# A change to a kernel

A Trainium2 kernel in raw Bass. Each change is traced through the code before it is run; then its result is given, and at the end why.

## The inputs

From the reference program:

~~~python
D_MODEL = 1024
BATCH = 1
SEQ = 128
DEPTH = 2
DEC_BATCH = 1
DEC_SEQ = 128
PAST_LEN = 128
GRID_W = 64
N_LAYERS_A = (DEPTH + 1) // 2
N_LAYERS_B = DEPTH // 2
A_HEADS = 8
A_DQK = 128
A_DV = 256
A_QK = A_HEADS * A_DQK
A_VW = A_HEADS * A_DV
A_IN_COLS = 2 * A_QK + 2 * A_VW + 4 * A_HEADS
A_CONV = 5
A_CHUNK = 64
B_CONV = 31
D_FF = 3584
N_EXPERTS = 8
TOP_K = 2
EPS = 1e-6
POS_THETA = 10000.0
kernel_name = 'hybrid_mlstm_conformer_diffusion_step'
_drawn_inputs = setup_inputs
def setup_inputs(seed: int = 0) -> dict:
    key = jax.random.key(seed)
    ks = jax.random.split(key, 32)
    nrm = lambda k, shape, s: jax.random.normal(k, shape, jnp.float32) * s
    gain = lambda k, shape: 1.0 + nrm(k, shape, 0.02)
    D = D_MODEL
    return {
        'x_prompt': nrm(ks[0], (BATCH, SEQ, D), 1.0),
        'x_sample': nrm(ks[1], (DEC_BATCH, DEC_SEQ, D), 1.0),
        'state_C': nrm(ks[2], (DEC_BATCH, N_LAYERS_A, 2, A_HEADS, A_DQK, A_DV), 0.5),
        'state_n': nrm(ks[3], (DEC_BATCH, N_LAYERS_A, 2, A_HEADS, A_DQK), 0.5),
        'state_m': nrm(ks[4], (DEC_BATCH, N_LAYERS_A, 2, A_HEADS), 1.0),
        'c': nrm(ks[5], (DEC_BATCH, D), 1.0),
        'c_ctx': nrm(ks[6], (D,), 1.0),
        'w_ada': nrm(ks[7], (DEPTH, D, 6 * D), 0.5 * D ** -0.5),
        'b_ada': nrm(ks[8], (DEPTH, 6 * D), 0.02),
        'norm_mix': gain(ks[9], (DEPTH, D)),
        'norm_ffn': gain(ks[10], (DEPTH, D)),
        'a_w_in': nrm(ks[11], (N_LAYERS_A, D, A_IN_COLS), D ** -0.5),
        'a_w_conv': nrm(ks[12], (N_LAYERS_A, A_CONV, 2 * A_QK), A_CONV ** -0.5),
        'a_b_gate': jnp.array([0.0, 3.0, 0.0, 3.0], jnp.float32)[None, :, None]
                    + nrm(ks[13], (N_LAYERS_A, 4, A_HEADS), 0.1),
        'a_gn': gain(ks[14], (N_LAYERS_A, A_VW)),
        'a_w_out': nrm(ks[15], (N_LAYERS_A, A_VW, D), A_VW ** -0.5),
        'b_w_pw1': nrm(ks[16], (N_LAYERS_B, D, 2 * D), D ** -0.5),
        'b_w_dw': nrm(ks[17], (N_LAYERS_B, B_CONV, D), B_CONV ** -0.5),
        'b_b_dw': nrm(ks[18], (N_LAYERS_B, D), 0.02),
        'b_norm': gain(ks[19], (N_LAYERS_B, D)),
        'b_w_pw2': nrm(ks[20], (N_LAYERS_B, D, D), D ** -0.5),
        'ff_w1': nrm(ks[21], (N_LAYERS_A, D, 2 * D_FF), D ** -0.5),
        'ff_w2': nrm(ks[22], (N_LAYERS_A, D_FF, D), D_FF ** -0.5),
        'moe_router': nrm(ks[23], (N_LAYERS_B, D, N_EXPERTS), D ** -0.5),
        'moe_w1': nrm(ks[24], (N_LAYERS_B, N_EXPERTS, D, 2 * D_FF), D ** -0.5),
        'moe_w2': nrm(ks[25], (N_LAYERS_B, N_EXPERTS, D_FF, D), D_FF ** -0.5),
        'norm_out': gain(ks[26], (D,)),
    }
def setup_inputs(seed=0):
    import zlib
    import numpy as np
    out = dict(_drawn_inputs(seed))
    spreads = {}
    factors = {'state_C': 4.525,
     'state_n': 8.0,
     'state_m': 6.698,
     'norm_ffn': 4.118,
     'a_gn': 6.973,
     'b_b_dw': 8.0,
     'b_norm': 6.695,
     'norm_out': 2.791}
    for name, (base, spread) in spreads.items():
        noise = np.random.default_rng([zlib.crc32(name.encode()), seed]).standard_normal(out[name].shape)
        drawn = base * np.exp(spread * noise) if base else spread * noise
        out[name] = __import__('jax').numpy.asarray(drawn.astype(out[name].dtype))
    for name, factor in factors.items():
        out[name] = (out[name] * factor).astype(out[name].dtype)
    return out
~~~

## The kernel

This version passes the check below. Parts that the changes do not touch are left out, as marked.

~~~python
import numpy as np
import concourse.bass as bass
from concourse import mybir
from contextlib import ExitStack
P = 128
D = 1024
KD = D // P
G = 2
T = G * P
HEADS = 8
DV = 256
DVA = DV + 1
# ... lines 13 to 15 left out
EXPERTS = 8
# ... lines 17 to 19 left out
Q_SCALE = float(P) ** -0.5
ROWS = 32 * (DIR - 1) + HEADS
BIG = 1e30
SLOTS = 7
STAGE = 3072
MIX = 2048
ADA_STAGES = 2 * 6 * D // 256
# ... lines 27 to 49 left out
for _q in range(GROUPS):
    EXPERT_ROWS += [("gate", _q, _k, 0) for _k in range(KD)] + [("up", _q, _k, 0) for _k in range(KD)]
    if _q:
        EXPERT_ROWS += [("down", _q - 1, _c, _h) for _c in range(GC) for _h in range(2)]
EXPERT_ROWS += [("down", GROUPS - 1, _c, _h) for _c in range(GC) for _h in range(2)]
# ... lines 55 to 62 stand in the diff
W_BUFS = 4
FF_CUTS = 2 * FC
FRONT = CUT * ROW // P
def behind(row):
    return min(row // CUT + W_BUFS, CUTS)
# ... lines 68 to 80 left out
C_MASK = 2 * P
C_DESC = C_MASK + DIR * P
C_EPS = C_DESC + G * EXPERTS
C_TRI = C_EPS + 1
C_IOTA = C_TRI + P
# ... lines 86 to 92 stand in the diff
    ALU = mybir.AluOpType
    ACT = mybir.ActivationFunctionType
    X = mybir.AxisListType.X
    ctx = ExitStack()
    with ctx:
        def sb(name, *shape):
            return ctx.enter_context(nc.sbuf_tensor(name, list(shape), f32))
        def sem(name):
            return ctx.enter_context(nc.semaphore(name))
        ring = sb("ring", P, SLOTS, STAGE)
        x = sb("x", P, G, D)
        xn = sb("xn", P, G, D)
        hT = sb("hT", P, KD, T)
        gate_b = sb("gate_b", P, G * D)
        so = sb("so", P, 2 * HEADS, T)
# ... lines 108 to 117 left out
        ss = sb("ss", P, G)
        rstd = sb("rstd", P, G)
        lnv = sb("lnv", P, G)
        small = sb("small", P, 16)
        root = sb("root", P, 4, G)
        f32r = mybir.dt.float32r
# ... lines 124 to 129 stand in the diff
            n = int(np.prod(shape))
            a = work[0:rows, at[0]:at[0] + n]
            at[0] += n
            assert at[0] <= WORK
            if len(shape) == 1:
                return a
            names = "abcd"[:len(shape)]
            return a.rearrange(f"p ({' '.join(names)}) -> p {' '.join(names)}",
                               **{k: v for k, v in zip(names, shape)})
        qkT = carve(2 * HEADS, T)
# ... lines 140 to 158 left out
        ca = carve(2, 2, T)
        eq = carve(2, 2, T)
# ... lines 161 to 163 left out
        fe = carve(2, T)
        fd = carve(T)
        pad31 = carve(KD, G, P + B_TAPS - 1)
        cv = carve(KD, T)
        odd = carve(T)
        z = carve(KD, T)
        ez = carve(KD, T)
        sqb = carve(2, T)
        rb = carve(T)
        assert at[0] <= WORK
        at[0] = 0
        work = so[:, :, :].rearrange("p c t -> p (c t)")
        ff_th = carve(2, T)
# ... lines 177 to 195 stand in the diff
        work = hT[:, :, :].rearrange("p k t -> p (k t)")
        gain_out = work[:, 0:D]
        th = carve(ROW)
        sg = carve(ROW)
        hid_tok = carve(ROW)
# ... lines 201 to 209 stand in the diff
        mask = cst[:, C_MASK:C_MASK + DIR * P].rearrange("p (d t) -> p d t", d=DIR)
        desc = cst[:, C_DESC:C_DESC + G * EXPERTS].rearrange("p (g e) -> p g e", g=G)
        eps = cst[:, C_EPS:C_EPS + 1]
        tri = cst[:, C_TRI:C_TRI + P]
        iota = cst[:, C_IOTA:C_IOTA + P]
        htok = xn
        first.close()
        def part(name, *shape):
            return ctx.enter_context(nc.sbuf_tensor(name, list(shape), f32r))
        w_hi, w_lo = part("w_hi", P, W_BUFS, CUT * ROW), part("w_lo", P, W_BUFS, CUT * ROW)
        hg = part("hg", P, 2, KD, P)
        hg_hi, hg_lo = hg[:, 0, :, :], hg[:, 1, :, :]
        hid = part("hid", P, 4, ROW)
        hid_hi, hid_lo = hid[:, 0:2, :], hid[:, 2:4, :]
        hT_hi = hg[:, :, :, :].rearrange("p a k t -> p (a k t)").rearrange("p (k t) -> p k t", t=T)
        hT_lo = [hid[:, 2:4, :].rearrange("p a (k t) -> p (a k) t", t=T), part("hT_lo", P, KD // 2, T)[:, :, :]]
# ... lines 226 to 232 stand in the diff
        stage_used = sem("stage_used")
        cond_exp, cond_ready = sem("cond_exp"), sem("cond_ready")
        dve_chain, act_chain = sem("dve_chain"), sem("act_chain")
        x_ready, ss_ready, rstd_ready, hs_squared = sem("x_ready"), sem("ss_ready"), sem("rstd_ready"), sem("hs_squared")
        xn0_ready, xn1_ready, turned = sem("xn0_ready"), sem("xn1_ready"), sem("turned")
        hT0_ready, hT1_ready = sem("hT0_ready"), sem("hT1_ready")
        mod_ready = sem("mod_ready")
        gates_psum, gate_raw, gate_abs, gate_ln = sem("gates_psum"), sem("gate_raw"), sem("gate_abs"), sem("gate_ln")
        gate_M, gate_exps, nat_ready, cols_psum, cols_ready = (sem("gate_M"), sem("gate_exps"), sem("nat_ready"),
                                                               sem("cols_psum"), sem("cols_ready"))
        memsets = sem("memsets")
        proj_out, conv_done, qk_exp, qk_done, so_ready = (sem("proj_out"), sem("conv_done"), sem("qk_exp"),
                                                          sem("qk_done"), sem("so_ready"))
        front, tmp_ready, p_ready, s_ready, kw_ready = (sem("front"), sem("tmp_ready"), sem("p_ready"),
                                                        sem("s_ready"), sem("kw_ready"))
        num_done, qc_used, num_used, hn_ready = sem("num_done"), sem("qc_used"), sem("num_used"), sem("hn_ready")
        c0_in = [sem("c0_in0"), sem("c0_in1")]
        c_stored = [sem("c_stored0"), sem("c_stored1")]
        m_stored, m_ready, y_stored = sem("m_stored"), sem("m_ready"), sem("y_stored")
        hT_back, og_ready = sem("hT_back"), sem("og_ready")
        gateb_psum, gateb_ready = sem("gateb_psum"), sem("gateb_ready")
        u_done, e_done, act_done = sem("u_done"), sem("e_done"), sem("act_done")
        glu_exp, glu_done, cv_ready, sq_ready, ssq_done = (sem("glu_exp"), sem("glu_done"), sem("cv_ready"),
                                                           sem("sq_ready"), sem("ssq_done"))
        rb_ready, z_ready, ez_ready, zs_ready = sem("rb_ready"), sem("z_ready"), sem("ez_ready"), sem("zs_ready")
        route_psum, route_gap, route_exp = sem("route_psum"), sem("route_gap"), sem("route_exp")
# ... lines 259 to 267 stand in the diff
        block = ctx.enter_context(nc.Block())
        def slot(n):
            return n % SLOTS
        def ada_stage(a):
# ... lines 272 to 280 left out
        def _(sp):
            def load(src, base, count, width, first=0):
                def one(n, row, j):
                    sp.wait_ge(stage_used, n - SLOTS + 1)
                    sp.dma_start(ring[:, slot(base + j), 0:width],
                                 src[bass.ds(row, 1), :, :].rearrange("o p n -> (o p) n")
                                 ).then_inc(loaded[slot(base + j)], 16)
                turns = count // SLOTS
                if turns > 1:
                    with sp.Fori(0, turns) as i:
# ... lines 291 to 297 left out
            for n in range(SLOTS):
                if n == 2:
                    sp.dma_start(x[:, :, :], x_in).then_inc(x_in_s, 16)
                    sp.dma_start(gate[:, 1, :], pos).then_inc(pos_in, 16)
                    sp.dma_start(cst[:, :], consts).then_inc(cst_in, 16)
                sp.dma_start(ring[:, n, 0:MIX], mix[n]).then_inc(loaded[n], 16)
# ... lines 304 to 306 left out
            def expert_stage(m, row, j):
                sp.dma_start(ring[:, slot(ST_MOE + j), :], moe[bass.ds(row, 1), :, :].rearrange("o p n -> (o p) n")
                             ).then_inc(loaded[slot(ST_MOE + j)], 16)
# ... lines 310 to 312 left out
            with sp.Fori(1, (EXPERTS - 1) * FC // SLOTS) as i:
# ... lines 314 to 316 left out
            sp.wait_ge(plan_ready, 1)
            items = sp.value_load(plan[0:1, 7:8], min_val=1, max_val=1 + OVER)
            with sp.Fori(0, items) as k:
                e = sp.value_load(plan[0:1, bass.ds(k + 1, 1)], min_val=0, max_val=EXPERTS - 1)
                with sp.Fori(0, FC // SLOTS) as i:
                    for j in range(SLOTS):
                        sp.wait_ge(split_ready, k * CUTS + i * (2 * SLOTS)
                                   + (FF_CUTS + (EXPERTS - 1) * CUTS + 2 * (j - SLOTS + 1)))
# ... lines 325 to 342 stand in the diff
            def link(ins):
                n_chain[0] += 1
                ins.then_inc(act_chain, 1)
                act.wait_ge(act_chain, n_chain[0])
# ... lines 347 to 352 left out
            def square_sum(q):
                act.wait_ge(x_ready, q + 1)
                act.activation(xn[:, 0, :], x[:, 0, :], ACT.Square, accum_out=ss[:, 0:1]).then_inc(ss_ready, 1)
                act.wait_ge(rstd_ready, q + 1)
            def norm_turn(q):
                square_sum(q)
                act.activation(xn[:, 0, :], x[:, 0, :], ACT.Copy, scale=rstd[:, 0:1]).then_inc(xn0_ready, 1)
# ... lines 360 to 367 left out
            def gate_copies(q):
                for i in range(4):
# ... lines 370 to 372 left out
                    act.activation(gate[:, i // 2, (i % 2) * 512:(i % 2 + 1) * 512], ps[:, i, :],
                                   ACT.Copy).then_inc(gateb_ready, 1)
# ... lines 375 to 378 left out
            for w in range(2):
                act.activation(rt[:, w, :, :], ps[0:ROWS, MISC, w * T:(w + 1) * T], ACT.Identity,
# ... lines 381 to 393 left out
            for s in range(N_IN):
                b = UB + s % 2
                act.wait_ge(stage_used, ST_IN + s + 1)
                if s < HEADS:
# ... lines 398 to 402 left out
                    act.activation(pad[:, s % 2, 1, :, 2:P + 2], ps[:, b, T:2 * T].rearrange("p (g t) -> p g t", g=G),
                                   ACT.Copy).then_inc(proj_out, 1)
                elif s < 2 * HEADS:
                    act.activation(vaug[:, :, s - HEADS, 0:DV], ps[:, b, :].rearrange("p (g v) -> p g v", g=G),
                                   ACT.Copy).then_inc(proj_out, 1)
# ... lines 408 to 424 left out
            for it in range(ITS):
# ... lines 426 to 429 left out
                if g == 0:
                    if h >= 2:
                        act.wait_ge(c_stored[h % 2], 16 * (h // 2))
                    act.activation(stc[:, h % 2, :, :], ps[:, QB:QB + 2, 0:DVA], ACT.Copy).then_inc(qc_used, 1)
# ... lines 434 to 448 left out
            def ff_high(c, j):
                n = ST_FF + c
                act.wait_ge(loaded[slot(n)], 16 * (n // SLOTS + 1))
# ... lines 452 to 456 left out
                act.activation(w_hi[:, (2 * c + j) % W_BUFS, :], ring[:, slot(n), j * CUT * ROW:(j + 1) * CUT * ROW],
                               ACT.Copy).then_inc(hi_ready, 1)
# ... lines 459 to 464 left out
            for b in range(2):
# ... lines 466 to 468 left out
                act.activation(hT_hi[:, ks, :], hT[:, ks, :], ACT.Copy).then_inc(hT_hi_ready, 1)
            gate_copies(1)
            for c in range(FC):
                for j in range(2):
                    if c + 1 < FC:
                        ff_high(c + 1, j)
                    if j == 0:
                        act.wait_ge(u_done, c + 1)
                        act.activation(ff_th[:, c % 2, :], ps[:, UB + c % 2, 0:T], ACT.Tanh, scale=0.5
# ... lines 478 to 480 left out
            for s in range(N_PW1):
                act.wait_ge(stage_used, pw1_stage(s) + 1)
                act.activation(fe[:, s % 2, :], ps[:, UB + s % 2, T:2 * T], ACT.Tanh, scale=0.5).then_inc(glu_exp, 1)
# ... lines 484 to 492 left out
            link(act.activation(rb, ps[:, YB, 0:T], ACT.Ln, scale=1.0 / D, bias=eps))
# ... lines 494 to 500 left out
            act.activation(tk[:, 3, :], tk[:, 2, :], ACT.Exp).then_inc(route_exp, 1)
            for b in range(2):
                act.wait_ge(htok_psum, b + 1)
                act.activation(htok[:, 0, b * 512:(b + 1) * 512], ps[:, YB + b, :], ACT.Copy).then_inc(htok_ready0, 1)
            def hg_high(i):
                act.wait_ge(gathered, i + 1)
                act.activation(hg_hi, ps[:, UB:UB + 2, :].rearrange("p b (k t) -> p (b k) t", k=4), ACT.Copy
                               ).then_inc(hg_hi_ready, 1)
            def last_output(i):
# ... lines 510 to 515 stand in the diff
            with act.Fori(0, items) as i:
# ... lines 517 to 526 stand in the diff
                            act.activation(th, ps[:, 2 * (q % 2), :], ACT.Tanh, scale=0.5).then_inc(e_done, 1)
                        if s == behind(TURN_ROW[q]):
                            act.wait_ge(hid_turned, i * GROUPS + (q + 1))
                            act.activation(hid_hi[:, q % 2, :], ps[:, 6, :], ACT.Copy).then_inc(hid_hi_ready, 1)
                    if s == behind(GATHER_ROW):
                        hg_high(i + 1)
                    if s < CUTS:
                        sl = slot(ST_MOE + s // 2)
                        if s % 2 == 0:
                            act.wait_ge(loaded[sl], i * (16 * FC // SLOTS) + 16 * ((ST_MOE + s // 2) // SLOTS + 1))
                        act.wait_ge(stage_used, i * CUTS + (ST_MOE + s - W_BUFS + 1))
                        act.activation(w_hi[:, s % W_BUFS, :], ring[:, sl, s % 2 * CUT * ROW:(s % 2 + 1) * CUT * ROW],
                                       ACT.Copy).then_inc(hi_ready, 1)
            last_output(items)
            act.wait_ge(act_done, items * GROUPS + FC)
            act.dma_start(gain_out, norm_out).then_inc(no_in, 16)
            square_sum(4)
            act.activation(xn[:, 0, :], x[:, 0, :], ACT.Copy, scale=rstd[:, 0:1]).then_inc(xn0_ready, 1)
# ... lines 545 to 553 left out
        def _(dve):
            n_chain = [0]
            def link(ins):
                n_chain[0] = n_chain[0] + 1
                ins.then_inc(dve_chain, 1)
                dve.wait_ge(dve_chain, n_chain[0])
            STT, TT, TS = dve.scalar_tensor_tensor, dve.tensor_tensor, dve.tensor_scalar
            def rsqrt(out, total, n, width, last=None):
                v, y, t = (root[:, i, 0:width] for i in range(3))
                bits = mybir.dt.int32
                link(TS(v, total, 1.0 / n, EPS, ALU.mult, ALU.add))
                link(TS(t.bitcast(bits), v.bitcast(bits), 1, None, ALU.logical_shift_right))
                link(TS(y.bitcast(bits), t.bitcast(bits), -1.0, float(0x5F3759DF), ALU.mult, ALU.add))
                for step in range(3):
                    link(TT(t, y, y, ALU.mult))
# ... lines 569 to 576 left out
            TT(silu_c[:, :], vec[:, V_COND:V_COND + KD * G], ce[:, :], ALU.mult).then_inc(cond_ready, 1)
            dve.wait_ge(x_in_s, 16)
            dve.wait_ge(pos_in, 16)
            TT(x[:, 1, :], x[:, 1, :], gate[:, 1, :], ALU.add).then_inc(x_ready, 1)
            def modulation(hv):
# ... lines 582 to 594 left out
                else:
                    TT(mod[:, v, ks, :], src, bias, ALU.add).then_inc(mod_ready, 1)
            def square_sum(q):
# ... lines 598 to 600 left out
                rsqrt(rstd[:, :], ss[:, :], D, G).then_inc(rstd_ready, 1)
                dve.wait_ge(rstd_ready, q + 1)
            def norm(q):
                dve.wait_ge(x_ready, q + 1)
                square_sum(q)
                TS(xn[:, 1, :], x[:, 1, :], rstd[:, 1:2], None, ALU.mult).then_inc(xn1_ready, 1)
            def norm_turn(q):
                if q > 0:
                    norm(q)
                for b in range(2):
# ... lines 611 to 613 left out
                    for i in range(4):
                        k = 4 * b + i
                        TS(hT[:, k, P:T], ps[:, YB + 2 + b, i * P:(i + 1) * P], scl[:, q, k, 1:2], mod[:, 3 * q, k, 1:2],
# ... lines 617 to 625 left out
            STT(rt[:, 4, :, :], rt[:, 3, :, :], -1.0, rt[:, 3, :, :], ALU.mult, ALU.min).then_inc(gate_abs, 1)
            dve.wait_ge(gate_ln, 1)
            link(STT(rt[:, 7, :, :], rt[:, 3, :, :], 0.0, rt[:, 6, :, :], ALU.min, ALU.subtract))
# ... lines 629 to 631 left out
            link(TT(row[:, 0:2, :], rt[:, 2, :, :], rt[:, 3, :, :], ALU.subtract))
            link(dve.tensor_tensor_scan(row[:, 6, :], one, row[:, 0, :], 0.0, ALU.mult, ALU.max))
            link(dve.tensor_tensor_scan(row[:, 7, :], one, row[:, 1, :], rc[:, 2:3], ALU.mult, ALU.max))
            link(TS(small[0:ROWS, 0:1], row[:, 6, P - 1:P], -1.0, None, ALU.mult))
            TT(rt[:, 4, :, :], rt[:, 3, :, :], row[:, 6:8, :], ALU.add).then_inc(gate_M, 1)
# ... lines 637 to 641 left out
            def conv_qk(s):
# ... lines 643 to 645 left out
                for t in range(A_TAPS):
                    for j in range(2):
# ... lines 648 to 650 left out
                        ins = (TS(out, src, w, None, ALU.mult) if t == 0 else STT(out, src, w, out, ALU.mult, ALU.add))
                    if t < A_TAPS - 1:
                        link(ins)
                ins.then_inc(conv_done, 1)
            def silu_qk(s):
# ... lines 656 to 661 stand in the diff
                    silu_qk(s - 1)
            silu_qk(HEADS - 1)
            dve.wait_ge(cols_psum, 1)
            gate_cols = ps[:, MISC, 0:6 * ROWS].rearrange("p (q r) -> p q r", q=6)
            dve.tensor_copy(col, gate_cols)
            link(TS(kscale, gate_cols[:, 4:6, :], 0.5, None, ALU.mult))
            TS(kscale[:, 0, :], kscale[:, 0, :], Q_SCALE, None, ALU.mult).then_inc(cols_ready, 1)
            for s in range(2 * HEADS, N_IN):
                i = 2 * (s - 2 * HEADS)
                dve.wait_ge(proj_out, s + 1)
                TS(so[:, i:i + 2, :], so[:, i:i + 2, :], 1.0, 0.5, ALU.add, ALU.mult).then_inc(so_ready, 1)
            def masked(it):
                dve.wait_ge(front, it + 1)
                TT(tmp[:, it % 2, :, :], ps[:, UB + it % 2, P:3 * P].rearrange("p (d t) -> p d t", d=DIR), mask,
                   ALU.add).then_inc(tmp_ready, 1)
            def out_gate(it):
                h, g = it // 2, it % 2
                dve.wait_ge(hT_back, it + 1)
                for c in range(2):
                    f = 2 * h + c
                    o = so[:, f, g * P:(g + 1) * P]
                    ins = STT(o, ps[:, UB + it % 2, c * P:(c + 1) * P], vec[:, V_GN + f:V_GN + f + 1], o,
# ... lines 684 to 688 left out
            for it in range(ITS):
                h, g = it // 2, it % 2
                b = UB + it % 2
# ... lines 692 to 696 left out
                for d in range(DIR):
                    ins = STT(sT[:, it % 2, d, :], pe_[:, it % 2, d, :], 0.25 * Q_SCALE, ps[:, b, 0:P], ALU.mult,
# ... lines 699 to 731 left out
                STT(hs, src[:, 1, 0:DV], small[:, 15:16], h0, ALU.mult, ALU.add).then_inc(num_used, 1)
# ... lines 733 to 736 left out
                TS(hn, hs, small[:, 6:7], None, ALU.mult).then_inc(hn_ready, 1)
# ... lines 738 to 741 left out
            def residual(q, last_stage, scale=1.0):
# ... lines 743 to 748 left out
                TT(x[:, :, :], x[:, :, :], gate, ALU.add).then_inc(x_ready, 1)
            def ff_low(c, j):
                n = 2 * c + j
                dve.wait_ge(hi_ready, n + 1)
                TT(w_lo[:, n % W_BUFS, :], ring[:, slot(ST_FF + c), j * CUT * ROW:(j + 1) * CUT * ROW],
                   w_hi[:, n % W_BUFS, :].bitcast(f32), ALU.subtract).then_inc(split_ready, 1)
# ... lines 755 to 758 left out
            for b in range(2):
                ks = slice(4 * b, 4 * b + 4)
                dve.wait_ge(hT_hi_ready, b + 1)
                TT(hT_lo[b], hT[:, ks, :], hT_hi[:, ks, :].bitcast(f32), ALU.subtract).then_inc(hT_lo_ready, 1)
# ... lines 763 to 777 left out
            for s in range(N_PW1):
# ... lines 779 to 786 left out
                for t in range(B_TAPS):
# ... lines 788 to 791 left out
                    elif t == 1:
                        ins = TS(to, src, w, None, ALU.mult)
                    else:
                        dve.wait_ge(dve_chain, begun + t - 1)
                        ins = STT(to, src, w, to, ALU.mult, ALU.add)
                    ins.then_inc(dve_chain, 1)
                n_chain[0] = begun + B_TAPS
                dve.wait_ge(dve_chain, n_chain[0])
                TT(out, out, even_odd[1], ALU.add).then_inc(cv_ready, 1)
# ... lines 801 to 804 left out
            for k in range(KD + 2):
                if k < KD:
                    STT(z[:, k, :], cv[:, k, :], vec[:, V_BNORM + k:V_BNORM + k + 1], rb, ALU.mult, ALU.mult
                        ).then_inc(z_ready, 1)
                if k >= 2:
                    dve.wait_ge(ez_ready, k - 1)
                    STT(z[:, k - 2, :], ez[:, k - 2, :], 1.0, z[:, k - 2, :], ALU.add, ALU.mult
# ... lines 812 to 814 left out
            def bc(a):
                return a.unsqueeze(2).to_broadcast([P, G, EXPERTS])
            dve.wait_ge(route_psum, 1)
            link(dve.tensor_copy(lg, ps[:, MISC, 0:G * EXPERTS].rearrange("p (g e) -> p g e", g=G)))
            cur = lg
            for j in range(2):
                link(dve.tensor_reduce(tk[:, j, :], cur, X, ALU.max))
                link(TT(key, cur, bc(tk[:, j, :]), ALU.is_equal))
                link(TT(key, key, desc, ALU.mult))
                link(dve.tensor_reduce(tk[:, 4 + j, :], key, X, ALU.max))
                link(TT(oh[:, j, :, :], desc, bc(tk[:, 4 + j, :]), ALU.is_equal))
                if j == 0:
                    link(STT(l2, oh[:, 0, :, :], -3e38, lg, ALU.mult, ALU.add))
                    cur = l2
            TT(sel, oh[:, 0, :, :], oh[:, 1, :, :], ALU.add).then_inc(sel_ready, 1)
            TT(tk[:, 2, :], tk[:, 1, :], tk[:, 0, :], ALU.subtract).then_inc(route_gap, 1)
            for b in range(2):
                dve.wait_ge(htok_psum, b + 3)
                dve.tensor_copy(htok[:, 1, b * 512:(b + 1) * 512], ps[:, YB + 2 + b, :]).then_inc(htok_ready1, 1)
            dve.wait_ge(route_exp, 1)
# ... lines 835 to 877 stand in the diff
            link(TS(plan_f[:, 0:1], rank[:, EXPERTS - 1:EXPERTS], float(EXPERTS), None, ALU.add))
            link(TS(plan_f[:, 7:8], rank[:, EXPERTS - 1:EXPERTS], 1.0, None, ALU.add))
            dve.tensor_copy(plan[0:1, :], plan_f[0:1, :]).then_inc(plan_ready, 1)
            def hg_low(i):
# ... lines 882 to 905 stand in the diff
                            dve.wait_ge(e_done, i * GROUPS + (FC + q + 1))
                            n_chain[0] = i * GROUPS + (start + q)
                            link(STT(sg, th, 1.0, ps[:, b, :], ALU.add, ALU.mult))
                            STT(hid_tok, sg, 0.5, ps[:, b + 1, :], ALU.mult, ALU.mult).then_inc(act_done, 1)
                        if s == behind(TURN_ROW[q]):
                            dve.wait_ge(hid_hi_ready, i * GROUPS + (q + 1))
                            TT(hid_lo[:, q % 2, :], ps[:, 6, :], hid_hi[:, q % 2, :].bitcast(f32), ALU.subtract
                               ).then_inc(hid_ready, 1)
                    if s == behind(GATHER_ROW):
                        hg_low(i + 1)
                    if s < CUTS:
                        dve.wait_ge(hi_ready, i * CUTS + (FF_CUTS + s + 1))
# ... lines 918 to 940 stand in the diff
            no = gain_out
            STT(xn[:, 1, :], x[:, 1, :], rstd[:, 1:2], no, ALU.mult, ALU.mult).then_inc(fin_ready, 1)
            dve.wait_ge(xn0_ready, 5)
            TT(xn[:, 0, :], xn[:, 0, :], no, ALU.mult).then_inc(fin_ready, 1)
        @block.tensor
        def _(pe):
            def arrived(n, j=None):
                j = n if j is None else j
                sl = slot(j)
                turn = n // SLOTS if isinstance(n, int) else None
                assert turn is not None
                pe.wait_ge(loaded[sl], 16 * (turn + 1))
                return ring[:, sl, :]
            def ada(a, n):
# ... lines 955 to 960 left out
                for j in range(2):
                    c = (2 * (a % 2) + j) * P
                    for k in range(KD):
                        ins = pe.matmul(ps[:, MODB + hv % 2, c:c + P], w[:, k * 256 + j * P:k * 256 + (j + 1) * P],
                                        silu_c[:, k * G:(k + 1) * G].unsqueeze(2).to_broadcast([P, G, P // G]), start=(k == 0), stop=(k == KD - 1))
                ins.then_inc(stage_used, 1)
            def norm_turn(q):
                for g in range(G):
                    pe.wait_ge([xn0_ready, xn1_ready][g], q + 1)
                    for b in range(2):
                        for i in range(4):
                            k = 4 * b + i
                            ins = pe.transpose(ps[:, YB + 2 * g + b, i * P:(i + 1) * P], xn[:, g, k * P:(k + 1) * P],
                                               ident)
# ... lines 975 to 1130 left out
            def square_sum(s):
                pe.wait_ge(sq_ready, s + 1)
                pe.matmul(ps[:, YB, 0:T], ones, sqb[:, s % 2, :], start=(s == 0), stop=(s == N_PW1 - 1)
                          ).then_inc(ssq_done, 1)
            for s in range(N_PW1):
# ... lines 1136 to 1138 left out
                for j in range(2):
                    for k in range(KD):
                        ins = pe.matmul(ps[:, UB + s % 2, j * T:(j + 1) * T], w[:, (j * KD + k) * P:(j * KD + k + 1) * P],
# ... lines 1142 to 1154 left out
            for g in range(G):
                for k in range(KD):
                    ins = pe.matmul(ps[:, MISC, g * EXPERTS:(g + 1) * EXPERTS], tokens(hT, k, g), wr[:, k, :],
# ... lines 1158 to 1160 left out
            for g in range(G):
                for b in range(2):
                    for i in range(4):
                        ins = pe.transpose(ps[:, YB + 2 * g + b, i * P:(i + 1) * P], tokens(hT, 4 * b + i, g), ident)
                    ins.then_inc(htok_psum, 1)
            pe.wait_ge(sel_ready, 1)
            for g in range(G):
                pe.matmul(ps[:, MISC, g * EXPERTS:(g + 1) * EXPERTS], tri, sel[:, g, :], start=True, stop=(g == 0))
                if g == 1:
                    pe.matmul(ps[:, MISC, g * EXPERTS:(g + 1) * EXPERTS], ones, sel[:, 0, :], start=False, stop=True)
            for g in range(G):
                ins = pe.matmul(ps[:, MISC, G * EXPERTS:(G + 1) * EXPERTS], ones, sel[:, g, :], start=(g == 0),
# ... lines 1173 to 1196 stand in the diff
            with pe.Fori(0, items) as i:
                pe.wait_ge(hg_ready, i + 1)
                for r, (kind, q, k, half) in enumerate(EXPERT_ROWS):
                    s = r // CUT
# ... lines 1201 to 1203 left out
                    if kind == "down":
                        if (k, half) == (0, 0):
                            pe.wait_ge(hid_ready, i * GROUPS + (q + 1))
                            if q == 0:
                                pe.wait_ge(y_ready, i + 1)
                        c = slice(k * P, (k + 1) * P)
# ... lines 1210 to 1216 left out
                    if r in UP_END:
                        ins.then_inc(u_done, 1)
                    if r in TURN_ROW:
                        t = TURN_ROW.index(r)
                        pe.wait_ge(act_done, i * GROUPS + (FC + t + 1))
# ... lines 1222 to 1242 stand in the diff
    cst = np.zeros((P, C_ALL), np.float32)
    cst[:, C_ID:C_ID + P] = np.eye(P)
    cst[:, C_ONE:C_ONE + P] = 1.0
    j, t = np.arange(P)[:, None], np.arange(P)[None, :]
    cst[:, C_MASK:C_MASK + P] = np.where(j <= t, 0.0, BIG)
# ... lines 1248 to 1255 left out
    quarter = D // 4
    freqs = (np.float32(10000.0) ** (-np.arange(quarter, dtype=np.float32) / quarter)).astype(np.float32)
    ar, ac = r[:, None] * freqs, c[:, None] * freqs
    pos = np.zeros((P, D), np.float32)
    pos[:, :] = np.concatenate([np.sin(ar), np.cos(ar), np.sin(ac), np.cos(ac)], axis=-1)
    return cst, pos
def kernel(**inputs):
    import concourse.bacc as bacc
    from concourse.bass_utils import run_bass_kernel_spmd
    a = {k: np.asarray(v) for k, v in inputs.items()}
    def chunks(v):
        return v.reshape(-1, P).T
    cond = np.stack([a["c_ctx"], a["c"][0]], axis=0).reshape(G, KD, P).transpose(2, 1, 0).reshape(P, KD * G)
    vecs = np.concatenate([chunks(a["b_ada"]), chunks(a["norm_mix"]), chunks(a["norm_ffn"]), chunks(a["a_gn"]),
                           chunks(a["b_b_dw"]), chunks(a["b_norm"]), chunks(a["a_w_conv"]), chunks(a["b_w_dw"]),
                           cond], axis=1)
    consts, pos = _constants()
    rowc = np.zeros((ROWS, 4), np.float32)
    w_gate = np.zeros((P, KD, 2, ROWS), np.float32)
# ... lines 1275 to 1281 left out
    def columns(w, width):
        n = w.shape[1] // width
# ... lines 1284 to 1322 left out
~~~

## The check

Each version is built for the chip and then run in the instruction-level simulator with its race detector on. The run must end, and the outputs must be finite and agree with the reference within bounds. A version can fail by a data race, a semaphore race, a deadlock, NaN or inf, wrong values, a read of memory that it has not written, or a refusal by the build. The simulator fills memory that was never written with NaN and refuses most reads of bytes that still belong to an earlier tile.

## Change 1, to the kernel above

~~~diff
--- before.py
+++ after.py
@@ -55,8 +55,7 @@
 assert len(EXPERT_ROWS) == FC * PER
 UP_END = [EXPERT_ROWS.index(("up", _q, KD - 1, 0)) for _q in range(GROUPS)]
 TURN_ROW = [UP_END[_q] + (8 if _q < GROUPS - 1 else 5) for _q in range(GROUPS)]
-SCATTER_ROWS = [40, 46, 52, 58]
-BACK_ROW = 66
+STORED_CUT = 20
 GATHER_ROW = 156
 CUT = 3
 CUTS = len(EXPERT_ROWS) // CUT
@@ -86,7 +85,7 @@
 C_ALL = C_IOTA + P
 OVER = (2 * G * P - 1) // (P + 1)
 ITEMS = EXPERTS + OVER
-COLS = ITEMS + 1
+ZEROED = ITEMS + 1 + OVER
 def mlstm_conformer_kernel(nc, vecs, consts, rowc, x_in, pos, w_gate, w_router, mix, ff, moe, c0, norm_out,
                            y_out, c_out, m_out):
     f32 = mybir.dt.float32
@@ -124,6 +123,9 @@
         first = ExitStack()
         plan_f = sb("plan_f", P, 8)
         plan = ctx.enter_context(nc.sbuf_tensor("plan", [1, 8], mybir.dt.int32))
+        dest = ctx.enter_context(nc.sbuf_tensor("dest", [P, 2 * 2 * G], mybir.dt.uint32))
+        xg = nc.dram_tensor("xg", [(ITEMS + 1) * P, D], f32)
+        yg = nc.dram_tensor("yg", [(ITEMS + 1) * P, D], f32)
         work = first.enter_context(nc.sbuf_tensor("work", [P, WORK], f32))
         at = [0]
         def carve(*shape, rows=P):
@@ -177,19 +179,18 @@
         ff_sg = carve(2, T)
         fact = carve(2, T)
         at[0] = 0
-        acc = carve(G, D)
+        xi = carve(D)
         y_sb = carve(D)
-        pick = carve(G, P)
-        pick_w = carve(G, P)
-        back = carve(G, P)
         lg = carve(G, EXPERTS)
         l2 = carve(G, EXPERTS)
         oh = carve(2, G, EXPERTS)
         key = carve(G, EXPERTS)
         tk = carve(9, G)
         sel = carve(G, EXPERTS)
-        item_pos = carve(G, COLS)
-        item_comb = carve(G, COLS)
+        place = carve(G, EXPERTS)
+        spill = carve(G, EXPERTS)
+        chosen = carve(2, G, EXPERTS)
+        at_row = carve(2, G)
         over = carve(4, EXPERTS)
         assert at[0] <= 2 * HEADS * T
         at[0] = 0
@@ -201,9 +202,9 @@
         more = OVER + 1
         hit = carve(more, EXPERTS)
         hit_desc = carve(more, EXPERTS)
-        prod = carve(G, more, EXPERTS)
-        prod_comb = carve(G, more, EXPERTS)
-        has, who, first_slots = carve(more), carve(more), carve(G, more)
+        has, who = carve(more), carve(more)
+        zeros = qkT[:, 0:D // T, :].rearrange("p c t -> p (c t)")
+        picked = ring[:, 0:2, 0:G * D].rearrange("p j (g n) -> p j g n", g=G)
         gate = gate_b[:, 0:G * D].rearrange("p (g d) -> p g d", g=G)
         ident = cst[:, C_ID:C_ID + P]
         ones = cst[:, C_ONE:C_ONE + P]
@@ -226,7 +227,6 @@
         ff_hi, ff_lo = (hid[:, _n, :].rearrange("p (c t) -> p c t", t=T) for _n in range(2))
         ps = ctx.enter_context(nc.psum_tensor("ps", [P, 8, 512], f32))
         MODB, MISC, UB, YB, QB = 0, 1, 2, 4, 6
-        LAST_BANKS = 0, 1, 7, 6
         vec_in, cst_in, x_in_s, pos_in, late_in = sem("vec_in"), sem("cst_in"), sem("x_in_s"), sem("pos_in"), sem("late_in")
         no_in = sem("no_in")
         loaded = [sem(f"loaded{i}") for i in range(SLOTS)]
@@ -259,9 +259,10 @@
         fin_ready = sem("fin_ready")
         sel_ready, pos_psum, plan_ready = sem("sel_ready"), sem("pos_psum"), sem("plan_ready")
         htok_psum, htok_ready0, htok_ready1 = sem("htok_psum"), sem("htok_ready0"), sem("htok_ready1")
-        pick_ready, gathered, picks_used = sem("pick_ready"), sem("gathered"), sem("picks_used")
-        hg_hi_ready, hg_ready, back_ready = sem("hg_hi_ready"), sem("hg_ready"), sem("back_ready")
-        y_ready, scattered, acc_added = sem("y_ready"), sem("scattered"), sem("acc_added")
+        gathered, hg_hi_ready, hg_ready, y_ready = sem("gathered"), sem("hg_hi_ready"), sem("hg_ready"), sem("y_ready")
+        zeros_ready, xg_zeroed, dest_ready, xg_stored = (sem("zeros_ready"), sem("xg_zeroed"), sem("dest_ready"),
+                                                         sem("xg_stored"))
+        xi_in, yg_stored, picked_in, all_stored = sem("xi_in"), sem("yg_stored"), sem("picked_in"), sem("all_stored")
         hi_ready, split_ready, front_used = sem("hi_ready"), sem("split_ready"), sem("front_used")
         hT_hi_ready, hT_lo_ready = sem("hT_hi_ready"), sem("hT_lo_ready")
         hid_turned, hid_hi_ready, hid_ready = sem("hid_turned"), sem("hid_hi_ready"), sem("hid_ready")
@@ -325,18 +326,48 @@
                         expert_stage(None, e * FC + i * SLOTS + j, j)
         @block.gpsimd
         def _(pool):
+            pool.memset(zeros, 0.0).then_inc(zeros_ready, 1)
             pool.memset(vaug[:, :, :, DV:DVA], 1.0).then_inc(memsets, 1)
             pool.wait_ge(x_ready, 1)
             pool.memset(pad[:, :, :, :, 0:2], 0.0).then_inc(memsets, 1)
             pool.memset(pad[:, :, :, :, P + 2:P + 4], 0.0).then_inc(memsets, 1)
+            pool.wait_ge(zeros_ready, 1)
+            pool.wait_ge(loaded[0], 16)
+            for i in range(ITEMS + 1):
+                pool.dma_start(xg[i * P:(i + 1) * P, :], zeros).then_inc(xg_zeroed, 16)
+            for i in range(EXPERTS + 1, ITEMS + 1):
+                pool.dma_start(yg[i * P:(i + 1) * P, :], zeros).then_inc(xg_zeroed, 16)
             for h in range(HEADS):
                 if h >= 2:
                     pool.wait_ge(num_done, 2 * (h - 2) + 2)
                 pool.dma_start(c0b[:, h % 2, :, :], c0[h]).then_inc(c0_in[h % 2], 16)
             pool.wait_ge(x_ready, 3)
             pool.memset(pad31, 0.0).then_inc(memsets, 1)
-            pool.memset(acc, 0.0).then_inc(acc_added, 1)
-            pool.memset(back, 0.0).then_inc(back_ready, 1)
+            pool.wait_ge(xg_zeroed, 16 * ZEROED)
+            pool.wait_ge(htok_ready0, 2)
+            pool.wait_ge(htok_ready1, 2)
+            pool.wait_ge(dest_ready, 1)
+            for j in range(2):
+                for g in range(G):
+                    n = j * G + g
+                    pool.indirect_dma_start(xg[:, :], bass.IndirectOffsetOnAxis(ap=dest[:, n:n + 1], axis=0),
+                                            htok[:, g, :], None).then_inc(xg_stored, 16)
+            pool.wait_ge(xg_stored, 64)
+            pool.dma_start(xi, xg[0:P, :]).then_inc(xi_in, 16)
+            pool.wait_ge(plan_ready, 1)
+            items = pool.value_load(plan[0:1, 0:1], min_val=EXPERTS, max_val=ITEMS)
+            with pool.Fori(0, items) as i:
+                pool.wait_ge(gathered, i + 1)
+                pool.dma_start(xi, xg[bass.ds((i + 1) * P, P), :]).then_inc(xi_in, 16)
+            pool.wait_ge(yg_stored, items * 16 + 16)
+            pool.memset(ss[:, :], 0.0).then_inc(all_stored, 1)
+            pool.wait_ge(all_stored, 1)
+            for g in range(G):
+                for j in range(2):
+                    n = 2 * G + j * G + g
+                    pool.indirect_dma_start(picked[:, j, g, :], None, yg[:, :],
+                                            bass.IndirectOffsetOnAxis(ap=dest[:, n:n + 1], axis=0)
+                                            ).then_inc(picked_in, 16)
         @block.scalar
         def _(act):
             n_chain = [0]
@@ -510,6 +541,8 @@
                 act.wait_ge(stage_used, i * CUTS + ST_MOE)
                 act.activation(y_sb.rearrange("p (b n) -> p b n", b=2), ps[:, YB:YB + 2, :], ACT.Copy
                                ).then_inc(y_ready, 1)
+                act.wait_ge(y_ready, i + 1)
+                act.dma_start(yg[bass.ds(i * P, P), :], y_sb).then_inc(yg_stored, 16)
             hg_high(0)
             act.wait_ge(plan_ready, 1)
             items = act.value_load(plan[0:1, 0:1], min_val=EXPERTS, max_val=ITEMS)
@@ -517,10 +550,8 @@
                 for s in range(CUTS + 1):
                     if s == W_BUFS:
                         last_output(i)
-                    if s == behind(BACK_ROW):
-                        act.wait_ge(picks_used, i + 1)
-                        act.activation(back, ps[:, 7, 0:T].rearrange("p (g t) -> p g t", g=G), ACT.Copy
-                                       ).then_inc(back_ready, 1)
+                    if s == STORED_CUT:
+                        act.wait_ge(yg_stored, i * 16 + 16)
                     for q in range(GROUPS):
                         if s == behind(UP_END[q]):
                             act.wait_ge(u_done, i * GROUPS + (FC + q + 1))
@@ -656,6 +687,7 @@
                 dve.wait_ge(qk_exp, s + 1)
                 STT(qkT[:, 2 * s:2 * s + 2, :], eq[:, s % 2, :, :], 1.0, ca[:, s % 2, :, :], ALU.add, ALU.mult
                     ).then_inc(qk_done, 1)
+            dve.wait_ge(xg_zeroed, 16 * ZEROED)
             for s in range(HEADS):
                 conv_qk(s)
                 if s >= 1:
@@ -835,43 +867,28 @@
             link(TS(tk[:, 6, :], tk[:, 3, :], 1.0, None, ALU.add))
             link(dve.reciprocal(tk[:, 7, :], tk[:, 6, :]))
             link(TT(tk[:, 8, :], tk[:, 7, :], tk[:, 3, :], ALU.mult))
-            link(TT(oh[:, 0, :, :], oh[:, 0, :, :], bc(tk[:, 7, :]), ALU.mult))
-            link(TT(oh[:, 1, :, :], oh[:, 1, :, :], bc(tk[:, 8, :]), ALU.mult))
-            own = item_comb[:, :, 0:EXPERTS]
-            link(TT(own, oh[:, 0, :, :], oh[:, 1, :, :], ALU.add))
             dve.wait_ge(pos_psum, 1)
-            slots = item_pos[:, :, 0:EXPERTS]
-            link(TT(key, ps[:, MISC, 0:G * EXPERTS].rearrange("p (g e) -> p g e", g=G), sel, ALU.mult))
-            link(STT(slots, sel, -1.0, key, ALU.add, ALU.add))
-            def make_picks(i):
-                for g in range(G):
-                    p = item_pos[:, g, bass.ds(i, 1)] if not isinstance(i, int) else item_pos[:, g, i:i + 1]
-                    w = item_comb[:, g, bass.ds(i, 1)] if not isinstance(i, int) else item_comb[:, g, i:i + 1]
-                    TS(pick[:, g, :], iota, p, None, ALU.is_equal)
-                    ins = TS(pick_w[:, g, :], iota, p, w, ALU.is_equal, ALU.mult)
-                ins.then_inc(pick_ready, 1)
-            make_picks(0)
             count, is_over, rank, order = (over[:, n, :] for n in range(4))
             link(dve.tensor_copy(count, ps[:, MISC, G * EXPERTS:(G + 1) * EXPERTS]))
             link(TS(is_over, count, float(P), None, ALU.is_gt))
             link(dve.tensor_tensor_scan(rank, cst[:, C_ONE:C_ONE + EXPERTS], is_over, 0.0, ALU.mult, ALU.add))
             link(TT(order, is_over, rank, ALU.mult))
-            over_items = slice(EXPERTS, COLS)
-            def each(a):
-                return a.unsqueeze(1).to_broadcast([P, G] + list(a.shape[1:]))
+            pos = ps[:, MISC, 0:G * EXPERTS].rearrange("p (g e) -> p g e", g=G)
+            link(STT(spill, order.unsqueeze(1).to_broadcast([P, G, EXPERTS]), -2.0, desc, ALU.add, ALU.add))
+            link(STT(spill, pos, float(P), spill, ALU.is_ge, ALU.mult))
+            link(TT(spill, spill, desc, ALU.subtract))
+            link(STT(place, spill, float(P), pos, ALU.mult, ALU.add))
+            link(TT(chosen, oh, place.unsqueeze(1).to_broadcast([P, 2, G, EXPERTS]), ALU.mult))
+            link(dve.tensor_reduce(at_row, chosen, X, ALU.add))
+            for n in range(2):
+                ins = TS(dest[:, n * 2 * G:(n + 1) * 2 * G], at_row.rearrange("p j g -> p (j g)"),
+                         float((EXPERTS + n) * P), None, ALU.add)
+            ins.then_inc(dest_ready, 1)
             link(TT(hit, order.unsqueeze(1).to_broadcast([P, more, EXPERTS]),
                     iota[:, 1:1 + more].unsqueeze(2).to_broadcast([P, more, EXPERTS]), ALU.is_equal))
-            TT(hit_desc, hit, desc[:, 0, :].unsqueeze(1).to_broadcast([P, more, EXPERTS]), ALU.mult)
-            for g in range(G):
-                of_group = [a[:, g, :].unsqueeze(1).to_broadcast([P, more, EXPERTS]) for a in (slots, own)]
-                STT(prod[:, g, :, :], of_group[0], -float(P), hit, ALU.add, ALU.mult)
-                ins = TT(prod_comb[:, g, :, :], of_group[1], hit, ALU.mult)
-            link(ins)
+            link(TT(hit_desc, hit, desc[:, 0, :].unsqueeze(1).to_broadcast([P, more, EXPERTS]), ALU.mult))
             dve.tensor_reduce(has, hit, X, ALU.add)
-            dve.tensor_reduce(who, hit_desc, X, ALU.add)
-            dve.tensor_reduce(first_slots, prod, X, ALU.add)
-            link(dve.tensor_reduce(item_comb[:, :, over_items], prod_comb, X, ALU.add))
-            STT(item_pos[:, :, over_items], first_slots, -1.0, each(has), ALU.add, ALU.add)
+            link(dve.tensor_reduce(who, hit_desc, X, ALU.add))
             STT(plan_f[:, 2:2 + OVER], has[:, 0:OVER], float(EXPERTS), who[:, 0:OVER], ALU.mult, ALU.subtract)
             dve.memset(plan_f[:, 1:2], float(EXPERTS - 1))
             dve.memset(plan_f[:, 5:7], 0.0)
@@ -882,24 +899,12 @@
                 dve.wait_ge(hg_hi_ready, i + 1)
                 TT(hg_lo, ps[:, UB:UB + 2, :].rearrange("p b (k t) -> p (b k) t", k=4),
                    hg_hi.bitcast(f32), ALU.subtract).then_inc(hg_ready, 1)
-            def add_output(i, n):
-                dve.wait_ge(scattered, i * 4 + (n + 1))
-                dve.wait_ge(acc_added, i * 4 + (n + 1))
-                a = acc[:, n // 2, (n % 2) * 512:(n % 2 + 1) * 512]
-                TT(a, ps[:, 7, :], a, ALU.add).then_inc(acc_added, 1)
             hg_low(0)
             dve.wait_ge(plan_ready, 1)
             items = dve.value_load(plan[0:1, 0:1], min_val=EXPERTS, max_val=ITEMS)
             start = n_chain[0]
             with dve.Fori(0, items) as i:
                 for s in range(CUTS + 1):
-                    for n in range(4):
-                        if s == behind(SCATTER_ROWS[n]):
-                            add_output(i, n)
-                    if s == behind(BACK_ROW) + 1:
-                        dve.wait_ge(picks_used, i + 1)
-                        dve.wait_ge(gathered, i + 1)
-                        make_picks(i + 1)
                     for q in range(GROUPS):
                         b = 2 * (q % 2)
                         if s == behind(UP_END[q]):
@@ -918,23 +923,14 @@
                         TT(w_lo[:, s % W_BUFS, :], ring[:, slot(ST_MOE + s // 2), s % 2 * CUT * ROW:(s % 2 + 1) * CUT * ROW],
                            w_hi[:, s % W_BUFS, :].bitcast(f32), ALU.subtract).then_inc(split_ready, 1)
             n_chain[0] = items * GROUPS + start
-            dve.wait_ge(acc_added, items * 4 + 1)
             dve.wait_ge(gateb_ready, 16)
-            link(TT(acc, acc, gate, ALU.mult))
-            link(TT(x[:, :, :], x[:, :, :], acc, ALU.add))
-            for n in range(5):
-                if n < 4:
-                    part_n = n // 2, slice((n % 2) * 512, (n % 2 + 1) * 512)
-                    dve.wait_ge(scattered, items * 4 + (n + 1))
-                    TT(acc[:, part_n[0], part_n[1]], ps[:, LAST_BANKS[n], :], gate[:, part_n[0], part_n[1]], ALU.mult
-                       ).then_inc(dve_chain, 1)
-                if n > 0:
-                    dve.wait_ge(dve_chain, n_chain[0] + n)
-                    ins = TT(x[:, before[0], before[1]], x[:, before[0], before[1]], acc[:, before[0], before[1]],
-                             ALU.add)
-                before = part_n
+            for g in range(G):
+                dve.wait_ge(picked_in, 32 * (g + 1))
+                link(TS(picked[:, 0, g, :], picked[:, 0, g, :], tk[:, 7, g:g + 1], None, ALU.mult))
+                link(STT(picked[:, 1, g, :], picked[:, 1, g, :], tk[:, 8, g:g + 1], picked[:, 0, g, :], ALU.mult, ALU.add))
+                link(TT(picked[:, 0, g, :], picked[:, 1, g, :], gate[:, g, :], ALU.mult))
+                ins = TT(x[:, g, :], x[:, g, :], picked[:, 0, g, :], ALU.add)
             ins.then_inc(x_ready, 1)
-            n_chain[0] = n_chain[0] + 4
             dve.wait_ge(no_in, 16)
             dve.wait_ge(x_ready, 5)
             square_sum(4)
@@ -1173,24 +1169,13 @@
                                 stop=(g == G - 1))
             ins.then_inc(pos_psum, 1)
             def gather(i):
-                pe.wait_ge(pick_ready, i + 1)
+                pe.wait_ge(xi_in, i * 16 + 16)
                 for k in range(KD):
-                    for g in range(G):
-                        ins = pe.matmul(ps[:, UB + k // 4, (k % 4) * P:(k % 4 + 1) * P], htok[:, g, k * P:(k + 1) * P],
-                                        pick[:, g, :], start=(g == 0), stop=(g == G - 1))
+                    ins = pe.transpose(ps[:, UB + k // 4, (k % 4) * P:(k % 4 + 1) * P], xi[:, k * P:(k + 1) * P], ident)
                 ins.then_inc(gathered, 1)
-            def scatter(i, n):
-                if n == 0:
-                    pe.wait_ge(y_ready, i + 1)
-                    pe.wait_ge(back_ready, i + 1)
-                pe.wait_ge(acc_added, i * 4 + (n + 1))
-                pe.matmul(ps[:, 7, :], back[:, n // 2, :], y_sb[:, (n % 2) * 512:(n % 2 + 1) * 512],
-                          start=True, stop=True).then_inc(scattered, 1)
             def product(out, hi, lo, w, start, stop):
                 w = (slice(None), w[0], slice(w[1], w[1] + ROW))
                 return three(out, hi, lo, w_hi[w], w_lo[w], start, stop)
-            pe.wait_ge(htok_ready0, 2)
-            pe.wait_ge(htok_ready1, 2)
             gather(0)
             pe.wait_ge(plan_ready, 1)
             items = pe.value_load(plan[0:1, 0:1], min_val=EXPERTS, max_val=ITEMS)
@@ -1222,21 +1207,8 @@
                         for c in range(GC):
                             ins = pe.transpose(ps[:, 6, c * P:(c + 1) * P], hid_tok[:, c * P:(c + 1) * P], ident)
                         ins.then_inc(hid_turned, 1)
-                    if r in SCATTER_ROWS:
-                        scatter(i, SCATTER_ROWS.index(r))
-                    if r == BACK_ROW:
-                        pe.wait_ge(acc_added, i * 4 + 5)
-                        for g in range(G):
-                            ins = pe.transpose(ps[:, 7, g * P:(g + 1) * P], pick_w[:, g, :], ident)
-                        ins.then_inc(picks_used, 1)
                     if r == GATHER_ROW:
                         gather(i + 1)
-            pe.wait_ge(acc_added, items * 4 + 1)
-            pe.wait_ge(y_ready, items + 1)
-            pe.wait_ge(back_ready, items + 1)
-            for n in range(4):
-                pe.matmul(ps[:, LAST_BANKS[n], :], back[:, n // 2, :], y_sb[:, (n % 2) * 512:(n % 2 + 1) * 512],
-                          start=True, stop=True).then_inc(scattered, 1)
 _INPUTS = ("vecs", "consts", "rowc", "x_in", "pos", "w_gate", "w_router", "mix", "ff", "moe", "c0", "norm_out")
 _OUTPUTS = (("y_out", (P, G, D)), ("c_out", (HEADS, P, DIR, DVA)), ("m_out", (ROWS, 1)))
 def _constants():
~~~

### Trace

1. The hunks, in order.
 - Constants: `SCATTER_ROWS`/`BACK_ROW` go, `STORED_CUT = 20` comes; `COLS` becomes `ZEROED = ITEMS + 1 + OVER`.
 - Buffers: SBUF `dest`; DRAM `xg` and `yg`; in `so`, `xi`, `place`, `spill`, `chosen`, `at_row`; `zeros` over `qkT`; `picked` over ring slots 0 and 1. `LAST_BANKS` goes.
 - Semaphores: pick, scatter and back go; `zeros_ready`, `xg_zeroed`, `dest_ready`, `xg_stored`, `xi_in`, `yg_stored`, `picked_in`, `all_stored` come.
 - Pool: zeroing, scatter to `xg`, per-item loads of `xi`, gather from `yg`.
 - Act: `y_sb` stored to `yg`, a wait at cut 20, no `back` copy.
 - DVE: a wait before `conv_qk`, row arithmetic, no picks or `add_output`, a new final combine.
 - PE: `gather` transposes `xi`; scatters and htok waits go.

2. Sizes. `OVER = 511 // 129 = 3`, `ITEMS = 11`, so `xg` and `yg` have 12 blocks of 128 rows. Zeroing DMAs are `range(12)`, 12, plus `range(9, 12)`, 3: 15 = `ZEROED` = 11+1+3. The wait is for 240, the full total, so no partial count meets it. `zeros` is 4 × 256 = 1024 columns = D. The new `so` carves are tens of words and replace two-group `acc` and the picks, so that area shrinks.

3. Who writes `zeros`? `pool.memset(zeros, 0.0)` does, and the pool waits `zeros_ready` before the DMAs read it. Could `silu_qk` overwrite it while a DMA reads? `dve.wait_ge(xg_zeroed, 16 * ZEROED)` stands before the loop that writes `qkT`. This closes. The zeroing DMAs depend on `loaded[0]`, `x_ready` 1 and the pool's own `zeros_ready` only, and none of them depends on DVE's new wait, so no cycle arises there.

4. Row numbers. The kept lines give `who` as the sum of `hit * desc`, and the expert as `8*has - who`, so `desc = 8 - e`. With pos below 128, `spill` is 0 - desc, `place` is -desc*128 + pos, and `dest` is 8*128 + place = e*128 + pos. With e = 3 and pos = 10: desc 5, place -630, dest 394 = 3*128 + 10. With pos at least 128 and order 1, spill is (1-2+desc) - desc = -1, place is -128 + pos, and dest is 1024 + pos - 128, the first row region of block 8. Item 8 is the first overflow item. The second set adds another 128, because `last_output(i)` stores item i-1 into block i. The removed slot formula used pos with a zero-based iota, so pos is zero-based here too. Values are small and exact in fp32.

5. Operands of those lines. Each STT has one PSUM input (`pos`) and one SBUF input, within the Trainium skill's limit of one PSUM tensor input per VectorE instruction. `pos` is local to the DVE function, so it does not hide the DRAM parameter from `_(sp)`. `oh` is no longer scaled in place, so `chosen` sums the bare row number, and weights stay in `tk` 7 and 8. Dependent steps carry `link`.

6. The item loads. The pool loads block 0, `xi_in` 16; `gather(0)` waits 16 and its last transpose raises `gathered` to 1. Pool trip 0 waits 1, loads block 1, `xi_in` 32; PE `gather(1)` at row 156 waits 32. Trip items-1 waits `gathered` items and loads block items, at most 11, which was zeroed. `gather(items)` consumes it. One load is in flight at a time, so each threshold has only one producer. Nothing waits for ever here.

7. Does the loss of the htok waits on PE expose a bank? `htok` halves are read from banks 4 to 7. Down products to banks 4 and 5 wait `y_ready`, raised by Act after its htok copies. Bank 6 transposes wait `act_done`, raised by DVE after its copies. Bank 7 is no longer used in the loop. Bank 1, holding pos and counts, is rewritten only after `plan_ready`, which DVE raises after reading them. Closed.

8. Storing `y_sb`. Act waits `y_ready` i+1, then stores; at s = 20 it waits `yg_stored` i*16+16. The next overwrite is at s = 4 of trip i+1. For i = 0 the wait is 16, for i = 10 it is 176, and the final store after 11 trips brings 192, the pool's `items * 16 + 16`. Block 0 receives finite leftovers of banks 4 and 5, and no `dest` in the second set points below 128. Closed.

9. Is ring slot 0 or 1 still in use when `picked` lands? The final `last_output(items)` waits `stage_used` at items*CUTS + ST_MOE, so PE has consumed every split, hence Act and DVE have finished reading the ring. The pool follows `yg_stored`. The `ss` memset also follows every earlier reader, and the next `ss` writers wait for `x_ready` 5, which needs `picked_in`. Closed.

10. The scatter. Four indirect DMAs write `xg` with no waits between them. Are rows distinct? A token's two experts differ and pos differs within an expert, so rows are unique. The wait `xg_stored, 64` is 4 × 16, the full total. A detector that takes `xg[:, :]` as the whole destination could object, but the actual rows are disjoint.

11. The final gather. The pool issues, with no wait between, g0/j0, g0/j1, g1/j0, g1/j1, all `.then_inc(picked_in, 16)`. DVE runs:
 `dve.wait_ge(picked_in, 32 * (g + 1))`
 For g = 1 the threshold is 64, the full total. For g = 0 it is 32 while up to 64 can arrive. Is 32 reachable without both g = 0 DMAs landing? The Trainium skill's DMA page says a DMA's 16 is a sum of +1 from engines that finish independently, and warns that with two DMAs in flight on one semaphore, early completions of the later fill the count. Example: 15 from g0/j0, 15 from g0/j1 and 2 from g1/j0 make 32 while two engines' shares of g0 have not landed.

12. Does anything else order it? DVE's next line multiplies `picked[:, 0, 0, :]` directly. The pool puts no wait between g = 0 and g = 1, and the skill says DMAs across the 16 engines are unordered. Nothing closes it; different increments can meet this wait. The stale bytes would be old expert weights in the ring. The kernel's other partial waits use one semaphore per parity or slot (`c0_in`, `loaded`), or one DMA in flight (`xi_in`, `yg_stored`).

13. Weighing. Routing, block indices, buffer reuse and loop counts close. The wait for 32 on `picked_in` with four DMAs in flight is a structural fault on every run, independent of data. It would first be reported as an ambiguous semaphore wait; the unordered read of `picked` is its consequence. The scatter of step 10 is a lesser possibility. The forecast is a semaphore race, uncertain only in whether the check treats the pool's DMAs as completing in order.

Verdict before the run: it fails with a semaphore race (chance of passing: 24 in 100).

### Result

The version failed with a semaphore race.

~~~text
SemaphoreRace: DVE (I-4254) waits for semaphore $195 picked_in >= 32, which can be met by Pool (I-618) (incremented it to 16), Pool (I-621) (incremented it to 32) and also by Pool (I-624) (incremented it to 48), Pool (I-627) (incremented it to 64): on hardware the wait may pass after either.
~~~

## Trying a fix

Steps 11 and 12 found this. Pool I-618 and I-621 are the g = 0 gathers, I-624 and I-627 the g = 1 gathers. All four raise `picked_in` without a wait between them, so DVE I-4254, waiting for 32 of 64, can pass on any mixture of them.

~~~diff
--- before.py
+++ after.py
@@ -926,5 +926,5 @@
             dve.wait_ge(gateb_ready, 16)
             for g in range(G):
-                dve.wait_ge(picked_in, 32 * (g + 1))
+                dve.wait_ge(picked_in, 64)
                 link(TS(picked[:, 0, g, :], picked[:, 0, g, :], tk[:, 7, g:g + 1], None, ALU.mult))
                 link(STT(picked[:, 1, g, :], picked[:, 1, g, :], tk[:, 8, g:g + 1], picked[:, 0, g, :], ALU.mult, ALU.add))
~~~

Four gathers at 16 each give exactly 64, so no partial mixture meets the wait and both groups of `picked` have landed before DVE reads either. The gathers do not depend on DVE's combine, so no cycle arises. The patch adds no semaphore and no space. The remaining risk is a second fault hidden behind the first: the ring overlay, a race between indirect DMAs over `xg`, or wrong row numbers. The other printed DMA counts hold, which favours a pass. Chance of passing: 84 in 100.

The patched version passed the check.

The run confirms that a wait for the full 64 removes the reported race and that no second fault shows in the check; the patched version was not run on a chip. It cures the fault but adds more order than needed: DVE's group 0 combine now also waits for both group 1 gathers, so their overlap is given up. A semaphore per group, with a wait for 32, would keep it.

## Why change 1 failed

Where several DMAs raise one semaphore and a wait asks for at least a count, an increment that the wait does not count is harmless only when it is ordered after the wait or after the increments that the wait counts. The group 1 gathers were ordered after neither. That DMA engines finish independently comes from the Trainium skill's DMA page.

Before the change no DMA stood here: DVE read PSUM after `dve.wait_ge(scattered, items * 4 + (n + 1))`, and PE's matmuls raised that count in program order.

A run on a chip could read stale data: the page reports stale reads measured on trn2 from shared semaphores. This kernel was not run on one.

The trace in hindsight. The forecast was right, by the cause that the message names. Step 11 decided it, and its sum holds, with one share of each group 0 gather missing. Step 12 correctly found no other order.

Step 5 is false where it says "Each STT has one PSUM input (`pos`)": the first, on `order` and `desc`, has none, the other two have one. Its limit still holds. Step 2 is false where it calls the new `so` carves tens of words: `xi` is `carve(D)`, 1024 words. The area still shrinks, since `acc` alone was 2048.

The doubt in step 13, whether pool DMAs count as completing in order, is settled for this wait: here they do not. The four scatters that step 10 suspected stand unchanged in the patched version, so the check accepts them. Step 9 rested on left-out lines that increment `stage_used`.

To carry over. When a change puts several DMAs on one semaphore, find for every wait the increments that it does not count, and ask whether each is ordered after the wait or after the increments that it counts. Where one is ordered after neither, the threshold does not show which DMA has landed.
